# A change to a kernel

A Trainium2 kernel in raw Bass. Each change is traced through the code before it is run; then its result is given, and at the end why.

## The inputs

From the reference program:

~~~python
D_MODEL = 1024
BATCH = 1
SEQ = 2048
DEPTH = 2
DEC_BATCH = 8
DEC_SEQ = 1
PAST_LEN = 16384
PAGE_SIZE = 128
MIX_WIDTH = D_MODEL
GLA_WIDTH = MIX_WIDTH // 2
RET_WIDTH = MIX_WIDTH - GLA_WIDTH
GLA_HEADS = 4
GLA_DV = GLA_WIDTH // GLA_HEADS
GLA_DK = GLA_DV // 2
GLA_RANK = 16
GLA_GATE_TAU = 16.0
RET_HEADS = 4
RET_DV = RET_WIDTH // RET_HEADS
RET_DK = RET_DV // 2
IN_COLS = (2 * GLA_HEADS * GLA_DK + 2 * GLA_WIDTH + GLA_RANK
           + 2 * RET_HEADS * RET_DK + 2 * RET_WIDTH)
CHUNK = 64
ROPE_BASE = 10000.0
EPS = 1e-6
GN_EPS = 1e-5
kernel_name = 'hymba_gla_retnet_hybrid_step'
F32 = jnp.float32
_drawn_inputs = setup_inputs
def setup_inputs(seed: int = 0) -> dict:
    key = jax.random.key(seed)
    ks = jax.random.split(key, 14)
    nrm = jax.random.normal
    return {
        'x_prompt': nrm(ks[0], (BATCH, SEQ, D_MODEL), F32),
        'x_sample': nrm(ks[1], (DEC_BATCH, DEC_SEQ, D_MODEL), F32),
        'state_gla': nrm(ks[2], (DEPTH, DEC_BATCH, GLA_HEADS, GLA_DK, GLA_DV), F32),
        'state_ret': nrm(ks[3], (DEPTH, DEC_BATCH, RET_HEADS, RET_DK, RET_DV), F32),
        'norm_w': 1.0 + 0.05 * nrm(ks[4], (DEPTH, D_MODEL), F32),
        'w_in': nrm(ks[5], (DEPTH, D_MODEL, IN_COLS), F32) * D_MODEL ** -0.5,
        'gla_w2': nrm(ks[6], (DEPTH, GLA_RANK, GLA_HEADS * GLA_DK), F32) * GLA_RANK ** -0.5,
        'gla_b': 0.1 * nrm(ks[7], (DEPTH, GLA_HEADS * GLA_DK), F32),
        'gla_norm_w': 1.0 + 0.05 * nrm(ks[8], (DEPTH, GLA_DV), F32),
        'ret_norm_w': 1.0 + 0.05 * nrm(ks[9], (DEPTH, RET_WIDTH), F32),
        'ret_norm_b': 0.02 * nrm(ks[10], (DEPTH, RET_WIDTH), F32),
        'w_out': nrm(ks[11], (DEPTH, MIX_WIDTH, D_MODEL), F32) * MIX_WIDTH ** -0.5,
        'final_norm_w': 1.0 + 0.05 * nrm(ks[12], (D_MODEL,), F32),
    }
def setup_inputs(seed=0):
    import zlib
    import numpy as np
    out = dict(_drawn_inputs(seed))
    spreads = {}
    factors = {'ret_norm_b': 5.104}
    for name, (base, spread) in spreads.items():
        noise = np.random.default_rng([zlib.crc32(name.encode()), seed]).standard_normal(out[name].shape)
        drawn = base * np.exp(spread * noise) if base else spread * noise
        out[name] = __import__('jax').numpy.asarray(drawn.astype(out[name].dtype))
    for name, factor in factors.items():
        out[name] = (out[name] * factor).astype(out[name].dtype)
    return out
~~~

## The kernel

This version passes the check below. Parts that the changes do not touch are left out, as marked.

~~~python
import itertools
from contextlib import ExitStack
import numpy as np
import concourse.bass as bass
from concourse import mybir
D, SEQ, DEPTH, DECB, PAST = 1024, 2048, 2, 8, 16384
HEADS, DK, DV, RANK = 4, 64, 128, 16
EPS, GN_EPS, TAU, ROPE_BASE = 1e-6, 1e-5, 16.0, 10000.0
TOK = 128
BLK = 512
TPB = BLK // TOK
NBLK = SEQ // BLK
KT = D // 128
GATE = KT * RANK
SLOTS = 33
RING = 3
AHEAD = 2
Z_BANK = "SSXSSX"
Z_READ = (5, 9, 13, 17, 21, 25)
HALVES = 2 * (SLOTS - 1)
STAGES = 8
V_H, V_LA, V_QR, V_QG = 1, 2, 6, 7
V_SP, V_SS = (8, 10), (9, 15)
V_SV, V_SN, V_SO = (13, 21), (16, 22), (17, 23)
V_MIX = 25
V_X0, V_X1, V_MS, V_NV, V_LAST = 26, 27, 31, 32, 34
MID = TOK // 2 - 1
class Count:
    def __init__(self, sem, per, base=0):
        self.sem, self.per, self.base = sem, per, base
    def at(self, n, k):
        return n * self.per + (self.base + k)
def build(nc, d):
    f32, f32r, u8 = mybir.dt.float32, mybir.dt.float32r, mybir.dt.uint8
    ALU, ACT = mybir.AluOpType, mybir.ActivationFunctionType
    ctx = ExitStack()
    with ctx:
        def sb(name, shape, dt=f32):
            return ctx.enter_context(nc.sbuf_tensor(name, shape, dt))
        def sem(name):
            return ctx.enter_context(nc.semaphore(name))
# ... lines 42 to 51 left out
        v_n = region[:, 2048:4096].rearrange("p (t n) -> p t n", t=TPB)
# ... lines 53 to 67 left out
        k_n = sb("k_n", [128, TPB, 256])
        a_ret = tmp[:, 1, :].rearrange("p (h n) -> p h n", h=HEADS)
        a_gla = sb("a_gla", [128, HEADS, TOK])
        s_ret = sb("s_ret", [128, 256])
        s_gla = sb("s_gla", [128, 256])
        s_mid = sb("s_mid", [128, 256])
# ... lines 74 to 90 left out
        small = sb("small", [128, 16])
# ... lines 92 to 121 left out
        bank = [ctx.enter_context(nc.psum_tensor(f"bank{i}", [128, 512], f32)) for i in range(8)]
        P, ATT, OB, ST, X = bank[0:4], bank[4], bank[5], bank[6], bank[7]
        SC = (ATT[:, 0:256], OB[:, 0:256])
        OUT = (ATT[:, 256:512], OB[:, 256:512])
# ... lines 126 to 136 left out
        att_ps, o_ps, st_ps, mt_ps = (Count(sem(n), 8) for n in ("att_ps", "o_ps", "st_ps", "mt_ps"))
        ht_ps = Count(sem("ht_ps"), 8)
        lr_sb, gate_l, ex_sb, em_sb, ex_one = Count(sem("lr_sb"), 1), Count(sem("gate_l"), 6), Count(sem("ex_sb"), 4), Count(sem("em_sb"), 2), Count(sem("ex_one"), 2)
        k_raw, v_sb, g_tanh, o_sb = Count(sem("k_raw"), 2), Count(sem("v_sb"), 8), Count(sem("g_tanh"), 8), Count(sem("o_sb"), 8)
        m_aff, mhi_sb, hhi_sb, h_sb = Count(sem("m_aff"), 4), Count(sem("mhi_sb"), 8), Count(sem("hhi_sb"), 8), Count(sem("h_sb"), 8)
        la_sb, q_raw, rope_st, qk_gla = Count(sem("la_sb"), 2), Count(sem("q_raw"), 2), Count(sem("rope_st"), 16), Count(sem("qk_gla"), 4)
        att_sb, sret_sb = Count(sem("att_sb"), 8), Count(sem("sret_sb"), 4)
        sgla_sb, cc_sb = Count(sem("sgla_sb"), 9), Count(sem("cc_sb"), 1)
# ... lines 145 to 157 left out
        def apart():
            c = next(columns)
            nc.vector.memset(spare[:, c:c + 1], 0.0)
        def buffer(h):
            return h % HALVES % RING if h // HALVES % NBLK == 1 and h % HALVES < 48 else h % STAGES
        def stage(h):
            i = buffer(h)
            if i == STAGES - 1:
                return v_row[:, 0:512]
            return w_stage[:, i, :] if i < RING else ss_row[:, 512 * (i - RING):512 * (i - RING) + 512]
        def used(j):
            return j // (SLOTS - 1) * SLOTS + j % (SLOTS - 1) + 2 + RING
        def in_decode(h):
            kind, j = h // HALVES % NBLK, h % HALVES // 2 + 1
            return kind == 0 and j <= 24 or kind == 1 and j > 24
# ... lines 173 to 185 left out
        def split_hi(act, h):
            if h >= DEPTH * NBLK * HALVES:
                return
            act.wait_ge(w_loaded[h % RING], (h // RING + 1) * 16)
            if h % 2 == 0 and h // 2 >= RING:
                act.wait_ge(slot_used, used(h // 2 - RING))
            c = slice(512 * (h % 2), 512 * (h % 2) + 512)
            nc.scalar.activation(w_hi[:, h // 2 % RING, c], stage(h), ACT.Copy).then_inc(hi_done, 1)
        def split_lo(pool, h):
            if h >= DEPTH * NBLK * HALVES:
                return
            pool.wait_ge(hi_done, h + 1)
            r, c = h // 2 % RING, slice(512 * (h % 2), 512 * (h % 2) + 512)
            pool.tensor_tensor(w_lo[:, r, c], stage(h), w_hi[:, r, c].bitcast(f32), ALU.subtract).then_inc(lo_done, 1)
        def blocks(l, body):
            for b in range(NBLK):
                body(l, l * NBLK + b, min(b, 2))
        def wait_bank(eng, n, u, j):
            if j < 3:
                eng.wait_ge(proj.sem, proj.at(n, 3 * u + j + 1))
            else:
                eng.wait_ge(slot_used, n * SLOTS + (4 * u + 5 + RING))
        def tile_stats(vec, buf, t, halves=(0, 1)):
            for s in halves:
                i = vec.bn_stats(xbn[:, t, 6 * s:6 * s + 6], buf[:, t, 512 * s:512 * s + 512])
            return i
        def mean_square(vec, count, n):
            vec.wait_ge(count.sem, count.at(n, 1))
            apart()
            for t in range(TPB):
                i = vec.bn_aggr(xagg[:, t, :], xbn[:, t, :])
            i.then_inc(count.sem, 1)
            vec.wait_ge(count.sem, count.at(n, 2))
            vec.tensor_tensor(xms[:, :], xagg[:, :, 0], xagg[:, :, 0], ALU.mult).then_inc(count.sem, 1)
            vec.wait_ge(count.sem, count.at(n, 3))
            vec.scalar_tensor_tensor(xvar[:, :], xms[:, :], EPS, xagg[:, :, 1], ALU.add, ALU.add).then_inc(count.sem, 1)
        def next_stats(vec, m, first=False):
            if not first:
                vec.wait_ge(x_in.sem, x_in.at(m, 64))
            for t in range(TPB):
                if first:
                    vec.wait_ge(x_first[t], 16)
                i = tile_stats(vec, xn, t)
            i.then_inc(xstat.sem, 1)
            mean_square(vec, xstat, m)
        def next_norm(vec, m):
            vec.wait_ge(rstd_x.sem, rstd_x.at(m, 1))
            for t in range(TPB):
                i = vec.tensor_scalar(xn[:, t, :], xn[:, t, :], xrs[:, t:t + 1], None, ALU.mult)
            i.then_inc(xn_sb.sem, 1)
        def next_hi(act, m, k):
            if k == 0:
                act.wait_ge(nw_in.sem, nw_in.at(m, 16))
            act.wait_ge(ht_ps.sem, ht_ps.at(m, k + 1))
            h4 = xn[:, :, 128 * k:128 * k + 128]
            nc.scalar.activation(h4, (X if k % 2 == 0 else ATT)[:, :].rearrange("p (t n) -> p t n", t=TPB), ACT.Copy, scale=nw[:, k:k + 1]).then_inc(h_sb.sem, 1)
            act.wait_ge(h_sb.sem, h_sb.at(m, k + 1))
            nc.scalar.activation(h_hi[:, k, :].rearrange("p (t n) -> p t n", t=TPB), h4, ACT.Copy).then_inc(hhi_sb.sem, 1)
        def next_lo(vec, m, k):
            vec.wait_ge(hhi_sb.sem, hhi_sb.at(m, k + 1))
            p4 = [a[:, k, :].rearrange("p (t n) -> p t n", t=TPB) for a in (h_lo, h_hi)]
            vec.tensor_tensor(p4[0], xn[:, :, 128 * k:128 * k + 128], p4[1].bitcast(f32), ALU.subtract).then_inc(hlo_sb.sem, 1)
        def next_transpose(pe, m, k):
            if k == 0:
                pe.wait_ge(xn_sb.sem, xn_sb.at(m, 1))
            dst = X if k % 2 == 0 else ATT
            if k >= 2:
                pe.wait_ge(h_sb.sem, h_sb.at(m, k - 1))
            for t in range(TPB):
                i = pe.transpose(dst[:, TOK * t:TOK * t + TOK], xn[:, t, 128 * k:128 * k + 128], ident[:, :])
            i.then_inc(ht_ps.sem, 1)
        block = ctx.enter_context(nc.Block())
        @block.sync
        def _(sp):
            def window(n, w):
                sp.wait_ge(slot_used, n * SLOTS + (w + RING))
            def load_next(m, t):
                src = d["x_prompt"] if m < NBLK or m == DEPTH * NBLK else d["acts"]
                if src is d["acts"]:
                    sp.wait_ge(stored.sem, stored.at(m - NBLK + 1, 0))
                c = m % NBLK * BLK + t * TOK
                sp.dma_start(xn[:, t, :], src[c:c + TOK, :]).then_inc(x_in.sem if m > 0 else x_first[t], 16)
            def load_nw(m):
                sp.dma_start(nw[:, :], d["nw_all"][m, :, :]).then_inc(nw_in.sem, 16)
            def store_out(n, t):
                l, b = n // NBLK, n % NBLK
                rows = slice(b * BLK + t * TOK, b * BLK + t * TOK + TOK)
                if l < DEPTH - 1:
                    sp.wait_ge(y_add.sem, y_add.at(n, 4 + t + 1))
                    sp.dma_start(d["acts"][rows, :], y_t[:, t, :]).then_inc(stored.sem, 16)
                else:
                    if t < 2:
                        sp.wait_ge(yn_sb.sem, yn_sb.at(b, t + 1))
                    else:
                        sp.wait_ge(yw_sb.sem, yw_sb.at(b, 2 * t - 2))
                    sp.dma_start(d["y_prompt"][rows, :], yn[:, t, :]).then_inc(stored.sem, 16)
            def load_par(l):
                sp.dma_start(par[:, :], d["par"][l, :, :]).then_inc(par_in, 16)
                sp.dma_start(w2b[:, :], d["w2b"][l, :, :]).then_inc(par_in, 16)
                sp.dma_start(wg[:, :, :], d["wg"][l, :, :, :]).then_inc(par_in, 16)
            def load_states(l, name):
                for i in range(2):
                    sp.dma_start(ss[:, i, :, :], d[name][l * 2 + i, :, :, :]).then_inc(state_in, 16)
            def save_states(l, name):
                for i in range(2):
                    sp.dma_start(d[name][l * 2 + i, :, :, :], ss[:, i, :, :]).then_inc(state_out, 16)
            def save_v(l, g):
                sp.wait_ge(z_sb.sem, z_sb.at(l, 2 + 3 * g))
                sp.dma_start(d["v_s"][2 * l + g, :, :], z_v).then_inc(v_out, 16)
            def load_v(l, g):
                sp.wait_ge(v_out, 16 * (2 * l + g + 1))
                for p in range(2):
                    for hh in range(2):
                        r = 32 * (2 * p + hh)
                        sp.dma_start(v_b[p][64 * hh:64 * hh + 64, :, :], d["v_s"][2 * l + g, r:r + DECB, :].unsqueeze(0).to_broadcast([64, DECB, DV])).then_inc(v_in.sem, 16)
# ... lines 301 to 303 left out
            for dst, name in ((ident, "ident"), (xs, "x_sample"), (cum, "cum"), (rmask, "rmask"), (kdec, "kdec"), (qdec, "qdec"),
                              (small, "small"), (gsum, "gsum"), (fin4, "fin4"), (bias_row, "bias_row")):
                sp.dma_start(dst[:], d[name]).then_inc(const_in, 16)
            load_par(0)
            for n in range(DEPTH * NBLK):
# ... lines 309 to 324 left out
                    if b == 1:
                        if w == 3:
                            sp.wait_ge(lo_done, n * HALVES)
                            load_states(l, "state_ret")
                        if w == 8:
                            sp.wait_ge(stored.sem, stored.at(n, 0))
                            load_v(l, 0)
                        if w == 9:
                            sp.wait_ge(s_v.sem, s_v.at(l, V_SS[0]))
                            save_states(l, "ret_s")
                            load_v(l, 1)
                            sp.wait_ge(state_out, l * 64 + 32)
                            sp.wait_ge(so_ps.sem, so_ps.at(l, 1))
                            load_states(l, "state_gla")
                        if w == 19:
                            sp.wait_ge(s_v.sem, s_v.at(l, V_SS[1]))
                            save_states(l, "gla_s")
                if b == 0:
                    save_v(l, 0)
                if b == NBLK - 1 and l < DEPTH - 1:
                    sp.wait_ge(gate_x.sem, gate_x.at(n, 2))
                    sp.wait_ge(s_v.sem, s_v.at(l, V_LAST))
                    load_par(l + 1)
                sp.wait_ge(st_ps.sem, st_ps.at(n, 8))
                src = d["x_prompt"] if l == 0 else d["acts"]
                if b == 1:
                    sp.wait_ge(s_v.sem, s_v.at(l, V_SS[1]))
                for t in range(TPB):
                    window(n, 25 + t)
                    sp.dma_start(y_t[:, t, :], src[b * BLK + t * TOK:b * BLK + t * TOK + TOK, :]).then_inc(res_in.sem, 16)
                if b == 0:
                    save_v(l, 1)
                sp.wait_ge(sgla_sb.sem, sgla_sb.at(n, 9))
                if l == DEPTH - 1:
                    sp.dma_start(fin_w, d["fin_w"]).then_inc(fin_in.sem, 16)
                if b == NBLK - 1:
                    sp.wait_ge(sret_sb.sem, sret_sb.at(n, 4))
                    sp.dma_start(d["ret_p"][l, :, :], s_ret[:, :]).then_inc(st_saved, 16)
                    sp.wait_ge(sgla_sb.sem, sgla_sb.at(n, 9))
                    sp.dma_start(d["gla_p"][l, :, :], s_gla[:, :]).then_inc(st_saved, 16)
                if n == (DEPTH - 1) * NBLK + 2:
                    sp.wait_ge(s_v.sem, s_v.at(l, V_LAST))
                    sp.dma_start(d["y_sample"], xsn[:, :]).then_inc(fin_out, 16)
            for t in range(TPB):
                store_out(DEPTH * NBLK - 1, t)
            sp.wait_ge(x_in.sem, x_in.at(DEPTH * NBLK, 64))
            sp.wait_ge(nw_in.sem, nw_in.at(DEPTH * NBLK, 16))
            sp.wait_ge(fin_out, 16)
            sp.wait_ge(st_saved, 16 * 2 * DEPTH + 32)
# ... lines 374 to 376 left out
        def _(pool):
# ... lines 378 to 385 left out
            def rsqrt(dst, src, s):
                pool.tensor_tensor(dst, src, half[0:dst.shape[0], 0:dst.shape[-1]], ALU.pow).then_inc(s, 1)
            def final_weight(n, i):
                b, t, c = n % NBLK, 2 + i // 2, slice(512 * (i % 2), 512 * (i % 2) + 512)
                pool.wait_ge(ya_sb.sem, ya_sb.at(b, i // 2 + 1))
                pool.wait_ge(fin_in.sem, fin_in.at(b, 16))
                pool.tensor_tensor(yn[:, t, c], yn[:, t, c], fin_w[:, c], ALU.mult).then_inc(yw_sb.sem, 1)
# ... lines 393 to 433 left out
        def _(pe):
            pe.wait_ge(const_in, 160)
            def sample_sum(l):
                pe.wait_ge(s_v.sem, s_v.at(l, V_MS - V_LAST))
                if l > 0:
                    pe.wait_ge(o_sb.sem, o_sb.at((l - 1) * NBLK + 2, 4))
                pe.matmul((ATT if l > 0 else ST)[:, 0:2], gsum[:, :], sms[:, :], start=True, stop=True).then_inc(xsum_ps.sem, 1)
            sample_sum(0)
            for k in range(KT):
                next_transpose(pe, 0, k)
            for l in range(DEPTH):
                def body(l, n, kind):
                    def hT_slot0():
# ... lines 447 to 451 left out
                        for k in range(KT):
                            r = slice(32 * (k % 4), 32 * (k % 4) + 32)
                            i = pe.matmul(ATT[r, :].rearrange("p (t n) -> p t n", t=TPB), wg[:, k, :], xn[:, :, 128 * k:128 * k + 128], start=(k < 4), stop=(k >= 4))
                        i.then_inc(slot_used, 1)
# ... lines 456 to 460 left out
                    def sample_transposed(l):
                        pe.wait_ge(s_v.sem, s_v.at(l, 0))
                        for c in range(2):
                            i = pe.transpose(ST[:, 128 * c:128 * c + 128], xsn[:, 128 * c:128 * c + 128], ident[:, :])
                        i.then_inc(xs_t.sem, 1)
                    def unit_slot(u, s):
# ... lines 467 to 511 left out
                    def free_sample_bank(u):
                        if u == 1:
                            pe.wait_ge(z_sb.sem, z_sb.at(l, 1))
                        elif u == 2:
                            pe.wait_ge(kn_sb.sem, kn_sb.at(n, 2))
                        elif u == 3:
                            pe.wait_ge(sret_sb.sem, sret_sb.at(n, 4))
                        elif u == 4:
                            pe.wait_ge(z_sb.sem, z_sb.at(l, 4))
                        elif u == 5:
                            pe.wait_ge(kn_sb.sem, kn_sb.at(n, 4))
                    def z_transposed(dst, u):
                        pe.wait_ge(z_sb.sem, z_sb.at(l, u + 1))
                        pe.transpose(dst, z_u, ident[:, :]).then_inc(zt_ps.sem, 1)
                    def sample_outputs(g):
                        if g == 0:
                            pe.wait_ge(kn_sb.sem, kn_sb.at(n, 2))
                        else:
                            pe.wait_ge(sret_sb.sem, sret_sb.at(n, 4))
                        pe.wait_ge(s_v.sem, s_v.at(l, V_SS[g]))
                        for p in range(2):
                            for t in range(DECB):
                                c, r = 128 * (2 * p + t // 4), 32 * (t % 4)
                                i = pe.matmul((X, ST)[g][r:r + 2, c:c + 128], q_s[:, g, p, t, :], ss[:, p, t, :], start=True, stop=True)
                        i.then_inc(so_ps.sem, 1)
                    def sample_outputs_t(g):
                        pe.wait_ge(s_v.sem, s_v.at(l, V_SN[g]))
                        pe.wait_ge(kn_sb.sem, kn_sb.at(n, 4)) if g else pe.wait_ge(o_sb.sem, o_sb.at(n, 4))
                        for c in range(4):
                            i = pe.transpose((ATT, X)[g][:, 128 * c:128 * c + 128], o_d[:, 128 * c:128 * c + 128], ident[:, :])
                        i.then_inc(ot_ps.sem, 1)
                    def sample_work(w):
                        if kind == 0:
                            if w == 2:
                                pe.wait_ge(lrs_sb.sem, lrs_sb.at(l, 1))
                                for q in range(2):
                                    i = pe.matmul(X[:, 144 + 8 * q:152 + 8 * q], w2b[0:32, 128 * q:128 * q + 128], lr_s[:, :], start=True, stop=True)
                                i.then_inc(gx_ps.sem, 1)
                            if w == 6:
# ... lines 551 to 570 left out
                    def free_bank(u, q):
# ... lines 572 to 575 left out
                        elif u == 2:
                            pe.wait_ge(v_sb.sem, v_sb.at(n, q + 1))
                        elif u == 3:
                            pe.wait_ge(g_silu.sem, g_silu.at(n, q + 1))
                        elif u == 4:
                            pe.wait_ge(qk_gla.sem, qk_gla.at(n, q + 1))
                        elif u == 5:
                            pe.wait_ge(v_sb.sem, v_sb.at(n, 4 + q + 1))
                        elif u == 6:
                            pe.wait_ge(g_silu.sem, g_silu.at(n, 4 + q + 1))
# ... lines 586 to 607 left out
                    def scores(g, t):
                        tile = slice(TOK * t, TOK * t + TOK)
                        if g == 0 and t == 0:
                            pe.wait_ge(rope_st.sem, rope_st.at(n, 16))
                            pe.wait_ge(em_sb.sem, em_sb.at(n, 2))
                        if t == 0:
                            pe.wait_ge(kn_sb.sem, kn_sb.at(n, 2 * g + 2))
                        else:
                            pe.wait_ge(att_sb.sem, att_sb.at(n, 4 * g + t))
                        for p in range(2):
                            for hh in range(2):
                                r = slice(64 * hh, 64 * hh + 64)
                                i = pe.matmul(SC[hh][:, 128 * p:128 * p + 128], k_t[r, p, tile], q_t[r, p, tile], start=True, stop=True)
                        i.then_inc(att_ps.sem, 1)
                    def outputs(g, t):
                        tile = slice(TOK * t, TOK * t + TOK)
                        a, s = (a_ret, s_ret) if g == 0 else (a_gla, s_mid)
                        pe.wait_ge(att_sb.sem, att_sb.at(n, 4 * g + t + 1))
                        pe.wait_ge(v_sb.sem, v_sb.at(n, 4 * g + t + 1))
                        if t == 0 and kind == 0:
                            pe.wait_ge(z_sb.sem, z_sb.at(l, 5 if g else 2))
                        if g + t > 0:
                            pe.wait_ge(o_sb.sem, o_sb.at(n, 4 * g + t))
                        if g == 0 and t > 0:
                            pe.wait_ge(sret_sb.sem, sret_sb.at(n, t))
                        if g == 1:
                            pe.wait_ge(sret_sb.sem, sret_sb.at(n, 4))
                            pe.wait_ge(sgla_sb.sem, sgla_sb.at(n, 1 + 2 * t))
                        for p in range(2):
                            for hh in range(2):
                                h, c = 2 * p + hh, slice(128 * p, 128 * p + 128)
                                pe.matmul(OUT[hh][:, c], a[:, h, :], v_n[:, t, 128 * h:128 * h + 128], start=(p == 0), stop=False, skip_group_check=True)
                        for p in range(2):
                            for hh in range(2):
                                r, c = slice(64 * hh, 64 * hh + 64), slice(128 * p, 128 * p + 128)
                                i = pe.matmul(OUT[hh][:, c], q_t[r, p, tile], s[r, c], start=False, stop=(p == 1), skip_group_check=True)
                        i.then_inc(o_ps.sem, 1)
                    def state_update(g, t):
                        if g == 1 and t == 0 and kind == 1:
                            pe.wait_ge(od_sb.sem, od_sb.at(l, 2))
                        for p in range(2):
                            for hh in range(2):
                                h, r = 2 * p + hh, slice(64 * hh, 64 * hh + 64)
                                i = pe.matmul(ST[r, 128 * p:128 * p + 128], k_n[:, t, 64 * h:64 * h + 64], v_n[:, t, 128 * h:128 * h + 128], start=True, stop=True)
                        i.then_inc(st_ps.sem, 1)
                    def mixed_t(g, t):
                        pe.wait_ge(normed.sem, normed.at(n, 4 * g + t + 1))
                        dst = X if g == 0 or t % 2 == 0 else ST
                        if g == 0:
                            pe.wait_ge(kn_sb.sem, kn_sb.at(n, 2)) if t == 0 else pe.wait_ge(m_aff.sem, m_aff.at(n, t))
                            if kind == 0:
                                pe.wait_ge(z_sb.sem, z_sb.at(l, 3))
                            if kind == 1:
                                pe.wait_ge(od_sb.sem, od_sb.at(l, 1))
                        elif t < 2:
                            pe.wait_ge(kn_sb.sem, kn_sb.at(n, 4))
                            pe.wait_ge(sgla_sb.sem, sgla_sb.at(n, 8))
                            if kind == 0:
                                pe.wait_ge(z_sb.sem, z_sb.at(l, 6))
                            if kind == 1:
                                pe.wait_ge(s_v.sem, s_v.at(l, V_SO[1]))
                        else:
                            pe.wait_ge(mix_sb.sem, mix_sb.at(n, 4 + t - 1))
                        for h in range(HEADS):
                            i = pe.transpose(dst[:, 128 * h:128 * h + 128], o_n[:, t, 128 * h:128 * h + 128], ident[:, :])
                        i.then_inc(mt_ps.sem, 1)
                    hT_slot0()
                    sample_work(0)
                    for w in range(1, SLOTS):
# ... lines 677 to 680 left out
                        if w == 1:
                            for hf, dst in ((0, ATT), (1, OB)):
                                if hf == 0:
                                    pe.wait_ge(lr_sb.sem, lr_sb.at(n, 1))
                                elif kind == 2:
                                    pe.wait_ge(s_v.sem, s_v.at(l, V_X1))
                                for t2 in range(2):
                                    t = 2 * hf + t2
                                    i = pe.matmul(dst[:, 256 * t2:256 * t2 + 256], lr_t[:, TOK * t:TOK * t + TOK], w2b[:, :], start=True, stop=True)
                                i.then_inc(gate_x.sem, 1)
                        if w == 4:
                            for p, dst in ((0, ATT), (1, OB)):
                                pe.wait_ge(la_sb.sem, la_sb.at(n, 2))
                                for t in range(TPB):
                                    i = pe.matmul(dst[:, TOK * t:TOK * t + TOK], la[:, t, 128 * p:128 * p + 128], cum[:, :], start=True, stop=True)
                                i.then_inc(cum_b.sem, 1)
                        if w in (7, 19):
                            keys_natural(w // 19)
                        for g, first in ((0, 8), (1, 20)):
                            t = w - first
                            if 1 <= t <= TPB:
                                outputs(g, t - 1)
                            if 0 <= t < TPB:
                                scores(g, t)
                            if 1 <= t <= TPB:
                                state_update(g, t - 1)
                        if 13 <= w < 17:
                            mixed_t(0, w - 13)
                        if w in (25, 26):
                            mixed_t(1, 2 * (w - 25))
                            mixed_t(1, 2 * (w - 25) + 1)
                        if 27 <= w < 31:
                            for k in (2 * (w - 27), 2 * (w - 27) + 1):
                                if k == 0:
                                    pe.wait_ge(mix_sb.sem, mix_sb.at(n, 7))
                                if k == 1:
                                    pe.wait_ge(att_sb.sem, att_sb.at(n, 8))
                                    if kind == 0:
                                        pe.wait_ge(zt_sb.sem, zt_sb.at(l, 4))
                                next_transpose(pe, n + 1, k)
                        if w == 31 and n % NBLK == NBLK - 1 and l < DEPTH - 1:
                            pe.wait_ge(mix_sb.sem, mix_sb.at(n, 8))
                            sample_transposed(l + 1)
                        sample_work(w)
                blocks(l, body)
        @block.scalar
        def _(act):
            def final_scale(n):
                act.wait_ge(y_add.sem, y_add.at(n, 8))
                act.wait_ge(rstd_y.sem, rstd_y.at(n % NBLK, 1))
                for t in (2, 3):
                    nc.scalar.activation(yn[:, t, :], y_t[:, t, :], ACT.Copy, scale=yrs[:, t:t + 1]).then_inc(ya_sb.sem, 1)
# ... lines 733 to 740 left out
            for l in range(DEPTH):
                def body(l, n, kind):
                    def z_out(w):
                        u = Z_READ.index(w)
                        if u in (2, 3, 5):
                            act.wait_ge(zt_ps.sem, zt_ps.at(l, {2: 1, 3: 2, 5: 3}[u]))
                        elif u == 4:
                            act.wait_ge(v_out, l * 32 + 16)
                        act.wait_ge(slot_used, n * SLOTS + (w + RING))
                        dst = z_v if u in (1, 4) else z_u
                        nc.scalar.activation(dst, (ST if Z_BANK[u] == "S" else X)[:, 0:128], ACT.Copy).then_inc(z_sb.sem, 1)
                    def sample_work(w):
                        if kind == 1 and w in (12, 18):
                            act.wait_ge(so_ps.sem, so_ps.at(l, 1 + w // 18))
                            act.wait_ge(ot_ps.sem, ot_ps.at(l, 1)) if w == 18 else act.wait_ge(v_out, l * 32 + 32)
                            nc.scalar.activation(o_d[:, :], (X, ST)[w // 18][:, :], ACT.Copy).then_inc(od_sb.sem, 1)
                        if kind != 0:
                            return
# ... lines 759 to 781 left out
                    for w in range(SLOTS):
# ... lines 783 to 792 left out
                        if w in (9, 21):
# ... lines 794 to 796 left out
                            for q in range(4):
                                wait_bank(act, n, 1 + 3 * g, q)
                                nc.scalar.activation(v_n[:, q, :], P[q][:, :], ACT.Copy).then_inc(v_sb.sem, 1)
                        if w in (13, 25):
                            g = w // 25
# ... lines 802 to 831 left out
                        for g, first in ((0, 10), (1, 22)):
                            t = w - first
                            if 0 <= t < TPB:
                                if g == 0 and t == 0 and n > NBLK * (DEPTH - 1):
                                    act.wait_ge(stored.sem, stored.at(n, 0))
                                act.wait_ge(o_ps.sem, o_ps.at(n, 4 * g + t + 1))
                                if t < TPB - 1:
                                    act.wait_ge(att_sb.sem, att_sb.at(n, 4 * g + t + 2))
# ... lines 840 to 862 left out
        def _(vec):
# ... lines 864 to 866 left out
            def step(i):
                i.then_inc(s_v.sem, 1)
            def sample_stats(l):
                step(vec.bn_stats(sbn[:, :], xs[:, :]))
                vec.wait_ge(s_v.sem, s_v.at(l, V_X1 + 1 - V_LAST))
                apart()
                step(vec.bn_aggr(sagg[:, :], sbn[:, :]))
                vec.wait_ge(s_v.sem, s_v.at(l, V_X1 + 2 - V_LAST))
                step(vec.tensor_tensor(smsq[:, :], sagg[:, 0:1], sagg[:, 0:1], ALU.mult))
                vec.wait_ge(s_v.sem, s_v.at(l, V_X1 + 3 - V_LAST))
                step(vec.tensor_tensor(sms[:, 0:1], smsq[:, :], sagg[:, 1:2], ALU.add))
            def sample_mean(l):
                vec.wait_ge(xsum_ps.sem, xsum_ps.at(l, 1))
                step(vec.tensor_scalar(svar[:, :], (ATT if l > 0 else ST)[:, 0:1], EPS, None, ALU.add))
            def sample_norm(l):
                vec.wait_ge(s_p.sem, s_p.at(l, 0))
                step(vec.tensor_scalar(xsn[:, :], xs[:, :], srs[:, :], None, ALU.mult))
                if l < DEPTH:
                    step(vec.memset(spare[:, 30:31], 0.0))
                else:
                    vec.wait_ge(s_v.sem, s_v.at(l, -1))
                    step(vec.tensor_tensor(xsn[:, :], xsn[:, :], fin4[:, :], ALU.mult))
# ... lines 889 to 898 left out
            for l in range(DEPTH):
                def body(l, n, kind):
                    def done(k):
                        vec.wait_ge(s_v.sem, s_v.at(l, k))
                    def sample_start(l):
                        vec.wait_ge(par_in, l * 48 + 48)
                        vec.wait_ge(xs_t.sem, xs_t.at(l, 1))
                        step(vec.tensor_tensor(hs[:, :, 0:8], ST[:, 0:256].rearrange("p (k b) -> p k b", b=32)[:, :, 0:8],
                                               par[:, 0:8].unsqueeze(2).to_broadcast([128, 8, 8]), ALU.mult))
                        vec.tensor_scalar(parh[:, :], par[:, 8:17], 0.5, None, ALU.mult)
                    def clear_states():
                        vec.wait_ge(st_saved, l * 32 + 32)
                        vec.memset(s_ret[:, :], 0.0)
                        vec.memset(s_gla[:, :], 0.0)
                    def sample_gate():
                        vec.wait_ge(gl_s.sem, gl_s.at(l, 3))
                        step(vec.scalar_tensor_tensor(al[:, :], X[:, 144:160], 0.0, gt[:, :], ALU.min, ALU.subtract))
# ... lines 916 to 930 left out
                    def sample_q_gla():
                        vec.wait_ge(zt_sb.sem, zt_sb.at(l, 3))
                        for hh in range(2):
                            r = slice(64 * hh, 64 * hh + 64)
                            vec.tensor_scalar(q_s[r, 1, :, :, hh], z_t[r, 8:10, :], DK ** -0.5, None, ALU.mult)
                        step(vec.tensor_copy(k_s[:, 1, :, :], z_t[:, 10:12, :]))
                    def sample_product(g):
                        vec.wait_ge(v_in.sem, v_in.at(l, 64 * g + 64))
                        for p in range(2):
                            i = vec.tensor_tensor(v_b[p], v_b[p], k_s[:, g, p, :].unsqueeze(2).to_broadcast([128, DECB, DV]), ALU.mult)
                        step(i)
                    def sample_state_ret():
                        done(V_SP[0])
                        vec.wait_ge(state_in, l * 64 + 32)
                        for p in range(2):
                            i = vec.scalar_tensor_tensor(ss[:, p, :, :], ss[:, p, :, :], small[:, 4 + p:5 + p], v_b[p], ALU.mult, ALU.add)
                        step(i)
                    def sample_decay_gla():
                        vec.wait_ge(state_in, l * 64 + 64)
                        vec.wait_ge(al_s.sem, al_s.at(l, 1))
                        s2 = ss[:, :, :, :].rearrange("p i b n -> p (i b) n")
                        step(vec.tensor_tensor(s2, s2, al[:, :].unsqueeze(2).to_broadcast([128, 16, 128]), ALU.mult))
                    def sample_state_gla():
                        done(V_SS[1] - 1)
                        for p in range(2):
                            i = vec.tensor_tensor(ss[:, p, :, :], ss[:, p, :, :], v_b[p], ALU.add)
                        step(i)
                    def sample_moments(g):
# ... lines 959 to 969 left out
                        if g == 0:
                            step(vec.tensor_scalar(ovar[:, :], oagg[:, :, 1], GN_EPS, None, ALU.add))
                        else:
                            step(vec.tensor_tensor(osq[:, :], oagg[:, :, 0], oagg[:, :, 0], ALU.mult))
                            done(first + 2)
                            step(vec.scalar_tensor_tensor(ovar[:, :], osq[:, :], EPS, oagg[:, :, 1], ALU.add, ALU.add))
                    def sample_normed(g):
                        vec.wait_ge(s_p.sem, s_p.at(l, g + 1))
                        for c in range(4):
                            oc = o_d[:, 128 * c:128 * c + 128]
                            if g == 0:
                                i = vec.tensor_scalar(oc, oc, oagg[:, c, 0:1], ors[:, c:c + 1], ALU.subtract, ALU.mult)
                            else:
                                i = vec.tensor_scalar(oc, oc, ors[:, c:c + 1], None, ALU.mult)
                        step(i)
                    def sample_affine(g):
                        vec.wait_ge(ot_ps.sem, ot_ps.at(l, g + 1))
                        src = (ATT, X)[g][:, :].rearrange("p (i a j r) -> p i a j r", i=2, a=2, j=4)
                        dst = o_s[:, 32 * g:32 * g + 32].rearrange("p (i h a j) -> p i h a j", i=2, h=2, a=2)
                        for i in range(2):
                            for hh in range(2):
                                h = 2 * i + hh
                                if g == 0:
                                    x = vec.tensor_scalar(dst[:, i, hh, :, :], src[:, i, :, :, hh], parh[:, 1 + h:2 + h], parh[:, 5 + h:6 + h], ALU.mult, ALU.add)
                                else:
                                    x = vec.tensor_scalar(dst[:, i, hh, :, :], src[:, i, :, :, hh], parh[:, 0:1], None, ALU.mult)
                        step(x)
                    def sample_mixed():
                        vec.wait_ge(tg_s.sem, tg_s.at(l, 2))
                        for g in range(2):
                            sv = sg_s[:, 32 * g:32 * g + 32].rearrange("p (a b) -> p a b", b=8)
                            i = vec.scalar_tensor_tensor(sv, sv, 1.0, z_t[:, 4 + 8 * g:8 + 8 * g, :], ALU.add, ALU.mult)
                        step(i)
                        done(V_MIX - 1)
                        for g in range(2):
                            c = slice(32 * g, 32 * g + 32)
                            i = vec.tensor_tensor(ms[:, 4 - 4 * g:8 - 4 * g, 0:8], o_s[:, c].rearrange("p (a b) -> p a b", b=8), sg_s[:, c].rearrange("p (a b) -> p a b", b=8), ALU.mult)
                        step(i)
                    def sample_residual(u):
                        vec.wait_ge(slot_used, n * SLOTS + (4 * (6 + u) + 5 + RING))
                        c = slice(128 * u, 128 * u + 128)
                        step(vec.tensor_tensor(xs[:, c], OB[:, 0:128], xs[:, c], ALU.add))
                    def sample_work(w):
                        if kind == 0:
# ... lines 1014 to 1047 left out
                                sample_mean(l + 1)
                    def keys(g):
                        for hf, src in ((0, X), (1, ATT)):
                            vec.wait_ge(kn_ps.sem, kn_ps.at(n, 2 * g + hf + 1))
                            dst = k_n[:, 2 * hf:2 * hf + 2, :]
                            if g == 0:
                                vec.tensor_tensor(dst.rearrange("p t (h n) -> p t h n", h=HEADS), src[:, :].rearrange("p (t h n) -> p t h n", t=2, h=HEADS),
                                                  kdec[:, :].unsqueeze(1).unsqueeze(3).to_broadcast([128, 2, HEADS, DK]), ALU.mult).then_inc(kn_sb.sem, 1)
                            else:
                                vec.tensor_copy(dst, src[:, :].rearrange("p (t n) -> p t n", t=2)).then_inc(kn_sb.sem, 1)
                    def scores(g, t):
                        vec.wait_ge(att_ps.sem, att_ps.at(n, 4 * g + t + 1))
                        if g == 1:
                            apart()
                        for hh in range(2):
                            a3 = SC[hh].rearrange("p (i n) -> p i n", i=2)
                            if g == 0:
                                m3 = rmask[:, :].rearrange("p (i h n) -> p i h n", i=2, h=2)[:, :, hh, :]
                                i = vec.tensor_tensor(a_ret.rearrange("p (i h) n -> p i h n", h=2)[:, :, hh, :], a3, m3, ALU.mult)
                            else:
                                i = vec.copy_predicated(a_gla[:, :, :].rearrange("p (i h) n -> p i h n", h=2)[:, :, hh, :],
                                                        gmask[:, :].unsqueeze(1).to_broadcast([128, 2, TOK]), a3)
                        i.then_inc(att_sb.sem, 1)
                    def state(g, t):
                        vec.wait_ge(st_ps.sem, st_ps.at(n, 4 * g + t + 1))
                        if g == 0:
                            if t > 0:
                                vec.wait_ge(sret_sb.sem, sret_sb.at(n, t))
                            for p in range(2):
                                c = slice(128 * p, 128 * p + 128)
                                i = vec.scalar_tensor_tensor(s_ret[:, c], s_ret[:, c], small[:, 6 + p:7 + p], ST[:, c], ALU.mult, ALU.add)
                            i.then_inc(sret_sb.sem, 1)
                            return
                        vec.wait_ge(sgla_sb.sem, sgla_sb.at(n, 1 + 2 * t))
                        vec.tensor_tensor(s_gla[:, :], ST[:, 0:256], s_mid[:, :], ALU.add).then_inc(sgla_sb.sem, 1)
                        vec.wait_ge(sgla_sb.sem, sgla_sb.at(n, 2 + 2 * t))
                        for p in range(2):
                            c = slice(128 * p, 128 * p + 128)
                            if t < TPB - 1:
                                i = vec.tensor_scalar(s_mid[:, c], s_gla[:, c], cc[:, p, t:t + 1], None, ALU.mult)
                            else:
                                i = vec.tensor_scalar(s_gla[:, c], s_gla[:, c], ex[:, p, 0, BLK - 1:BLK], None, ALU.mult)
                        i.then_inc(sgla_sb.sem, 1)
                    def stats(g, t):
                        z, base = t % 2, 3 * t if g == 0 else 12 + 4 * t
                        vec.wait_ge(o_sb.sem, o_sb.at(n, 4 * g + t + 1))
                        for h in range(HEADS):
                            i = vec.bn_stats(bns[:, z, h, :], o_n[:, t, 128 * h:128 * h + 128])
                        i.then_inc(ostat.sem, 1)
                        vec.wait_ge(ostat.sem, ostat.at(n, base + 1))
                        apart()
                        for h in range(HEADS):
                            i = vec.bn_aggr(agg[:, z, h, :], bns[:, z, h, :])
                        i.then_inc(ostat.sem, 1)
                        vec.wait_ge(ostat.sem, ostat.at(n, base + 2))
                        if g == 0:
                            vec.tensor_scalar(var[:, z, :], agg[:, z, :, 1], GN_EPS, None, ALU.add).then_inc(ostat.sem, 1)
                        else:
                            vec.tensor_tensor(msq[:, z, :], agg[:, z, :, 0], agg[:, z, :, 0], ALU.mult).then_inc(ostat.sem, 1)
                            vec.wait_ge(ostat.sem, ostat.at(n, base + 3))
                            vec.scalar_tensor_tensor(var[:, z, :], msq[:, z, :], EPS, agg[:, z, :, 1], ALU.add, ALU.add).then_inc(ostat.sem, 1)
                    def norm(g, t):
                        z = t % 2
                        vec.wait_ge(rstd_o.sem, rstd_o.at(n, 4 * g + t + 1))
                        for h in range(HEADS):
                            oh = o_n[:, t, 128 * h:128 * h + 128]
                            if g == 0:
                                i = vec.tensor_scalar(oh, oh, agg[:, z, h, 0:1], rstd[:, z, h:h + 1], ALU.subtract, ALU.mult)
                            else:
                                i = vec.tensor_scalar(oh, oh, rstd[:, z, h:h + 1], None, ALU.mult)
                        i.then_inc(normed.sem, 1)
                    def silu(g):
                        for q in range(4):
                            vec.wait_ge(g_tanh.sem, g_tanh.at(n, 4 * g + q + 1))
                            vec.scalar_tensor_tensor(g_t[:, q, :], g_t[:, q, :], 1.0, P[q][:, :], ALU.add, ALU.mult).then_inc(g_silu.sem, 1)
                    def mixed(g, t):
                        gate = g_t[:, :, TOK * t:TOK * t + TOK]
# ... lines 1125 to 1130 left out
                        else:
# ... lines 1132 to 1134 left out
                            vec.wait_ge(mlo_sb.sem, mlo_sb.at(n, 4 + t - 1 if t >= 2 else 4))
                            src = (X if t % 2 == 0 else ST)[:, :].rearrange("p (h n) -> p h n", h=HEADS)
                            vec.scalar_tensor_tensor(dst, src, parh[:, 0:1], gate, ALU.mult, ALU.mult).then_inc(mix_sb.sem, 1)
                            tile = slice(TOK * t, TOK * t + TOK)
                            vec.wait_ge(mix_sb.sem, mix_sb.at(n, 4 + t + 1))
                            vec.tensor_copy(m_hi[:, 0:4, tile], dst).then_inc(mhi_sb.sem, 1)
                            vec.wait_ge(mhi_sb.sem, mhi_sb.at(n, 4 + t + 1))
                            vec.tensor_tensor(m_lo[:, 0:4, tile], dst, m_hi[:, 0:4, tile].bitcast(f32), ALU.subtract).then_inc(mlo_sb.sem, 1)
                    def rotate():
# ... lines 1144 to 1154 left out
                        for i_ in (2, 3, 0, 1):
# ... lines 1156 to 1168 left out
                            vec.wait_ge(rope_st.sem, rope_st.at(n, c + 3))
                            vec.tensor_tensor(buf, buf, r_tmp[:, :], ALU.add).then_inc(rope_st.sem, 1)
                            c += 4
                    if n == 0:
                        sample_start(l)
                    for w in range(1, SLOTS):
# ... lines 1175 to 1183 left out
                        if w == 8:
# ... lines 1185 to 1189 left out
                            for p in range(2):
                                c = slice(128 * p, 128 * p + 128)
                                i = vec.tensor_scalar(s_mid[:, c], s_gla[:, c], em[:, 0, p, 0:1], None, ALU.mult)
                            i.then_inc(sgla_sb.sem, 1)
                        if w == 13:
                            silu(0)
# ... lines 1196 to 1227 left out
                        if w == 29:
                            for q in range(4):
                                vec.wait_ge(res_in.sem, res_in.at(n, 64))
                                wait_bank(vec, n, 6, q)
                                vec.tensor_tensor(y_t[:, q, 0:512], P[q][:, :], y_t[:, q, 0:512], ALU.add).then_inc(y_add.sem, 1)
                        if 28 <= w < 32:
                            next_lo(vec, n + 1, 2 * (w - 28))
# ... lines 1235 to 1242 left out
                    for q in range(4):
                        wait_bank(vec, n, 7, q)
                        vec.tensor_tensor(y_t[:, q, 512:1024], P[q][:, :], y_t[:, q, 512:1024], ALU.add).then_inc(y_add.sem, 1)
                        if q > 0 and l == DEPTH - 1:
                            vec.wait_ge(y_add.sem, y_add.at(n, 4 + q))
# ... lines 1248 to 1269 left out
    def tables(pos):
        ang = (pos.astype(np.float32)[None, :] * freq[:, None]).astype(np.float32).astype(np.float64)
        return np.cos(ang), np.sin(ang) * sign[:, None]
# ... lines 1273 to 1276 left out
    small = np.zeros((128, 16), np.float32)
# ... lines 1278 to 1284 left out
def kernel(x_prompt, x_sample, state_gla, state_ret, norm_w, w_in, gla_w2, gla_b,
# ... lines 1286 to 1318 left out
    def state_in(s, order):
        s = s[:, :, :, order, :].reshape(DEPTH, DECB, 2, 2, 64, DV)
        return np.ascontiguousarray(s.transpose(0, 2, 3, 4, 1, 5).reshape(DEPTH * 2, 128, DECB, DV))
    rope, qdec, small, gamma = rotary_tables()
# ... lines 1323 to 1329 left out
    def by_group(a):
        out = np.zeros((4, 32, 2, 128), np.float32)
        out[:, :DECB] = a.reshape(DECB, 2, 4, 128).transpose(2, 0, 1, 3)
        return out.reshape(128, 256)
# ... lines 1334 to 1343 left out
    for name, a in ins.items():
        arrays["in_" + name] = np.ascontiguousarray(a)
        d[name] = nc.dram_tensor("in_" + name, a.shape, mybir.dt.from_np(a.dtype), kind="ExternalInput").ap()
    for name, shape in outs.items():
        kind = "Internal" if name in ("acts", "v_s") else "ExternalOutput"
        d[name] = nc.dram_tensor("out_" + name, shape, mybir.dt.float32, kind=kind).ap()
# ... lines 1350 to 1352 left out
    def prompt_state(a, order):
        a = a.reshape(DEPTH, 2, 64, 2, DV)
        a = np.stack([a[:, h % 2, :, h // 2, :] for h in range(HEADS)], axis=1)
        return a[:, None, :, order, :]
    def sample_state(a, order):
        a = a.reshape(DEPTH, 2, 2, 64, DECB, DV).transpose(0, 4, 1, 2, 3, 5).reshape(DEPTH, DECB, HEADS, 64, DV)
        return a[:, :, :, order, :]
# ... lines 1360 to 1364 left out
~~~

## The check

Each version is built for the chip and then run in the instruction-level simulator with its race detector on. The run must end, and the outputs must be finite and agree with the reference within bounds. A version can fail by a data race, a semaphore race, a deadlock, NaN or inf, wrong values, a read of memory that it has not written, or a refusal by the build. The simulator fills memory that was never written with NaN and refuses most reads of bytes that still belong to an earlier tile.

## Change 1, to the kernel above

~~~diff
--- before.py
+++ after.py
@@ -645,10 +645,11 @@
                     def state_update(g, t):
                         if g == 1 and t == 0 and kind == 1:
                             pe.wait_ge(od_sb.sem, od_sb.at(l, 2))
+                        pe.wait_ge(v_sb.sem, v_sb.at(n, 4 * g + t + 1))
                         for p in range(2):
                             for hh in range(2):
-                                h, r = 2 * p + hh, slice(64 * hh, 64 * hh + 64)
-                                i = pe.matmul(ST[r, 128 * p:128 * p + 128], k_n[:, t, 64 * h:64 * h + 64], v_n[:, t, 128 * h:128 * h + 128], start=True, stop=True)
+                                h, r, c = 2 * p + hh, slice(64 * hh, 64 * hh + 64), 256 * (t % 2) + 128 * p
+                                i = pe.matmul(ST[r, c:c + 128], k_n[:, t, 64 * h:64 * h + 64], v_n[:, t, 128 * h:128 * h + 128], start=True, stop=True)
                         i.then_inc(st_ps.sem, 1)
                     def mixed_t(g, t):
                         pe.wait_ge(normed.sem, normed.at(n, 4 * g + t + 1))
@@ -702,8 +703,9 @@
                                 outputs(g, t - 1)
                             if 0 <= t < TPB:
                                 scores(g, t)
-                            if 1 <= t <= TPB:
+                            if t in (1, 3):
                                 state_update(g, t - 1)
+                                state_update(g, t)
                         if 13 <= w < 17:
                             mixed_t(0, w - 13)
                         if w in (25, 26):
@@ -1069,17 +1071,18 @@
                                                         gmask[:, :].unsqueeze(1).to_broadcast([128, 2, TOK]), a3)
                         i.then_inc(att_sb.sem, 1)
                     def state(g, t):
-                        vec.wait_ge(st_ps.sem, st_ps.at(n, 4 * g + t + 1))
+                        vec.wait_ge(st_ps.sem, st_ps.at(n, 4 * g + t // 2 * 2 + 2))
+                        st = ST[:, 256 * (t % 2):256 * (t % 2) + 256]
                         if g == 0:
                             if t > 0:
                                 vec.wait_ge(sret_sb.sem, sret_sb.at(n, t))
                             for p in range(2):
                                 c = slice(128 * p, 128 * p + 128)
-                                i = vec.scalar_tensor_tensor(s_ret[:, c], s_ret[:, c], small[:, 6 + p:7 + p], ST[:, c], ALU.mult, ALU.add)
+                                i = vec.scalar_tensor_tensor(s_ret[:, c], s_ret[:, c], small[:, 6 + p:7 + p], st[:, c], ALU.mult, ALU.add)
                             i.then_inc(sret_sb.sem, 1)
                             return
                         vec.wait_ge(sgla_sb.sem, sgla_sb.at(n, 1 + 2 * t))
-                        vec.tensor_tensor(s_gla[:, :], ST[:, 0:256], s_mid[:, :], ALU.add).then_inc(sgla_sb.sem, 1)
+                        vec.tensor_tensor(s_gla[:, :], st, s_mid[:, :], ALU.add).then_inc(sgla_sb.sem, 1)
                         vec.wait_ge(sgla_sb.sem, sgla_sb.at(n, 2 + 2 * t))
                         for p in range(2):
                             c = slice(128 * p, 128 * p + 128)
~~~

### Trace

1. Hunks in order.
   - Hunk 1, `state_update`: adds a wait on `v_sb` at `4*g+t+1` and moves the output in `ST` to column `256*(t%2)+128*p`.
   - Hunk 2, PE loop: the updates run in pairs at t = 1 and t = 3, i.e. w = 9, 11 for g = 0 and w = 21, 23 for g = 1.
   - Hunk 3, vector `state`: waits `st_ps` at `4*g + t//2*2 + 2` and reads `st = ST[:, 256*(t%2):...+256]`, in both the retention and the GLA form.

2. Coverage and counts. At w = 9 the PE issues updates 0 and 1, and at w = 11 updates 2 and 3. At w = 21 and 23 it does the same for g = 1. That is eight increments of `st_ps` per block, matching `Count(..., 8)`. The vector waits are 2, 2, 4, 4 for g = 0 and 6, 6, 8, 8 for g = 1. Each names the end of the pair that holds its tile, so both halves of the bank are complete before either is read.

3. Columns and flags. For t = 0, p = 0, 1 the matmuls write 0:128 and 128:256. For t = 1 they write 256:384 and 384:512. The output is 128 columns of fp32 inside the 512-column bank. Slice `st[:, c]` with c = 0:128 and 128:256 gives the same columns back. Rows are 0:64 and 64:128, as before. Every matmul is a complete `start=True, stop=True` group. By the Trainium skill's PSUM page `first_mm` clears bits over the bank and quadrants but no data, so update 1 cannot damage update 0.

4. Can update 2 overwrite update 0, or collide in the bank, before the vector engine has read it? At w = 11 `outputs(0, 2)` comes first, with `pe.wait_ge(sret_sb.sem, sret_sb.at(n, t))`, t = 2. Count 2 means states 0 and 1 are both done. For g = 1 at w = 23 the wait is `sgla_sb.at(n, 1 + 2 * t)` = 5. The counts are 1 for the first `s_mid`, 2 and 3 for state 0, 4 and 5 for state 1. Both reads of `ST` lie behind it. At w = 21 `outputs(1, 0)` waits `sret_sb` 4, so all retention reads are finished. The bank is never written and read together.

5. Does a cycle appear? At w = 10 `outputs(0, 1)` needs `sret_sb` 1. State 0 now needs `st_ps` 2, issued at w = 9, so it can run. At w = 12 `outputs(0, 3)` needs `sret_sb` 3, and state 2 needs `st_ps` 4, issued at w = 11. For g = 1, w = 22 needs `sgla_sb` 3 with `st_ps` 6 from w = 21, and w = 24 needs 7 with `st_ps` 8 from w = 23. The pair at w = 9 stands behind `scores(0, 1)`, which waits only `att_sb` 1, and update 0 stood there before too. No vector wait asks for a later PE item than before within its own pair.

6. The new `v_sb` wait. Update 1 at w = 9 wants count 2, and update 3 at w = 11 wants 4. The scalar engine does all four copies at its w = 9. `wait_bank(act, n, 1, q)` asks `proj` 4, 5, 6 and, for q = 3, `slot_used` at 12 + n*SLOTS. By `used(j)` the offset is RING, slot 0 gives one and slot 1 the second, so 12 means slots 0 to 8. At w = 21 the unit is 4, and its fourth bank asks for slots up to 20. All are issued before w = 9 and w = 21. The setup at lines 794 to 796 is left out. `v_n[:, 1]` and `v_n[:, 3]` are therefore written before the early updates read them, and `k_n` is whole because `scores(g, 0)` waited `kn_sb` at `2 * g + 2`.

7. Did anything rely on the last update following the last output? Before the change `st_ps` 4 and 8 came after `outputs(g, 3)`. Now they come one slot earlier, at w = 11 and 23, while `outputs(g, 3)` stays at w = 12 and 24. For `v_n` at g = 1, the scalar copies at w = 21 wait for unit 4's projections, slots 17 and later. The Trainium skill's TensorE page says MATMULs complete in program order, so `outputs(0, 3)` is past. `keys(1)` writes `k_n` after `kn_ps` from w = 19, which is also past.

8. The printed waiter on `st_ps` 8 is sync: `sp.wait_ge(st_ps.sem, st_ps.at(n, 8))`, followed by loads of `y_t[:, t, :]` behind `window(n, 25 + t)`. Could a load overwrite something `outputs(1, 3)` still reads? `window(n, 25)` asks for slots up to 24, and the increment of slot 24 may precede `outputs(1, 3)` in that slot (`unit_slot` is partly left out). So `y_t[:, 0]` can now load while that output runs.

9. What `y_t` shares is in the omitted declarations. `y_t` has 4 × 1024 columns and `v_n` is `region[:, 2048:4096]`. If `y_t` is `region` from 0, `v_n[:, 3]` lies at 3584:4096, inside `y_t[:, 3]`. That load waits `window(n, 28)`, slots up to 27, and slot 27 is issued after w = 24, so PE order covers it. `y_t[:, 2]` holds `v_n[:, 0:2]`, last read by the updates at w = 21, and is safe.

10. The remaining danger is `q_t` at 0:1024. In block b = 1 sync adds `sp.wait_ge(s_v.sem, s_v.at(l, V_SS[1]))` before the same loads, and `load_v` waits `stored` at n before filling `v_b`. Two `v_b` tiles of 8 × 128 columns make 2048, and both waits suggest that `v_b` occupies the first half of `y_t`. `v_b` is live from w = 8 of b = 1, when `q_t` is also live, so `q_t` could not share those bytes. This is inference from the waits, since the declarations are not printed.

11. Other users of `ST` columns 256:512.
    - `sample_outputs(1)` writes across all 512 columns after `sret_sb` 4, and update (1, 0) waits `od_sb` 2, which frees it.
    - `mixed_t(1, 1)` writes `ST` after `sgla_sb` 8, the add of state 3, the last `ST` read.
    - Sample projections in kind 0 use 0:128 and are read before `z_sb` 2 and 5, which `outputs(g, 0)` awaits.
    - `sample_transposed` runs at w = 31.
    - The destinations of `z_transposed` are chosen in `sample_work`, partly left out.

12. Operands. `st` as a plain [128, 256] fp32 PSUM view is the only PSUM input of the `tensor_tensor`; `s_mid` is in SBUF. In the retention form `s_ret` and the scalar in `small` are in SBUF too. One PSUM tensor input is allowed on VectorE.

13. Weighing. The bank halves, the counts and the reuse of `ST` all close on printed waits. The riskiest new access is the load of `y_t[:, 0]`, possible while `outputs(1, 3)` runs. For `v_n`, `window(n, 25 + t)` closes it at t = 3. For `q_t` it rests on the inferred sharing with `v_b`. A data race there is the main alternative. The forecast is that the version passes.

Verdict before the run: it passes the check (chance of passing: 75 in 100).

### Result

The version failed with a data race.

~~~text
RaceCondition: Single-core race (core 0)
WRITE(s_ret) without proper synchronization with prior op READ(s_ret) which is PE instruction #519, but this WRITE is only synchronized with PE instructions through #514.
Prior Instruction I-2345 :  PE Matmult out=[dt.float32@bank4_set+256:[[512, 128], [1, 128]]] in=[dt.float32@s_ret_set:[[256, 64], [1, 128]], dt.float32@region_set+384:[[9216, 64], [1, 128]]] start_tensor_calc=False stop_tensor_calc=False tile_size=(64, 128) tile_position=(0, 0) 
Current Instruction I-15812 : DVE TensorScalarPtr wait:S[sret_sb]>=3 out=[dt.float32@s_ret_set:[[256, 128], [1, 128]]] in=[dt.float32@s_ret_set:[[256, 128], [1, 128]], dt.float32@small_set+6:[[16, 128], [1, 1]], dt.float32@bank6_set+256:[[512, 128], [1, 128]]] op0=AluOpType.mult reverse0=False op1=AluOpType.add reverse1=False apply_transpose=False is_tensor_scalar_addr=False is_scalar_tensor_tensor=True is_tensor_tensor_scan=False negate_second_output=False 
~~~

## Trying a fix

The message sets a VectorE write of `s_ret`, waiting `sret_sb` 3 and reading bank 6 at +256, against PE #519, which reads `s_ret` and `region` +384. These are `state(0, 3)` and `outputs(0, 3)`, tile 384:512 of `q_t`; the write is ordered only through #514. Formerly `st_ps` 4 followed that output. Now `if t in (1, 3)` issues update 3 at w = 11, before the output at w = 12, so `st_ps` no longer proves the old state was read. `state(0, 1)`, and `state(1, 1)` rewriting `s_mid`, have the same slip. The repair must make each state wait for its own output: `o_ps` at `4 * g + t + 1`, keeping paired updates. Sync's `st_ps` 8 lost the same guarantee before loading `y_t`, which likely shares `region`; it needs `o_ps` 8.

~~~diff
--- before.py
+++ after.py
@@ -347,4 +347,5 @@
                     load_par(l + 1)
                 sp.wait_ge(st_ps.sem, st_ps.at(n, 8))
+                sp.wait_ge(o_ps.sem, o_ps.at(n, 8))
                 src = d["x_prompt"] if l == 0 else d["acts"]
                 if b == 1:
@@ -1073,4 +1074,5 @@
                     def state(g, t):
                         vec.wait_ge(st_ps.sem, st_ps.at(n, 4 * g + t // 2 * 2 + 2))
+                        vec.wait_ge(o_ps.sem, o_ps.at(n, 4 * g + t + 1))
                         st = ST[:, 256 * (t % 2):256 * (t % 2) + 256]
                         if g == 0:
~~~

`o_ps` rises on the last matmul of each output, so the waits put every rewrite of `s_ret` and `s_mid` behind its reader. They ask for nothing later than the original `st_ps` waits did, so no cycle should appear, and no count changes. Sync regains its order after `outputs(1, 3)`. What remains is a left-out use of `ST` columns 256:512, such as a destination of `z_transposed`, or a left-out waiter on `st_ps`. Passing is likely. Chance of passing: 82 in 100.

The patched version passed the check.

The run bears out that the `o_ps` waits cure the fault. For t = 0 and 2 the wait adds nothing, since the paired update already follows that output. For `state(1, 3)`, which writes only `s_gla`, it restores order that `s_mid` does not need. The pairs in `ST` stay. The sync hunk was not tested alone, and its shared `region` was a guess at left-out declarations. The patched version was not run on a chip.

## Why change 1 failed

Before the change, `state_update(g, t - 1)` followed `outputs(g, t - 1)` in the same slot. Matmuls complete in program order, as the Trainium skill's TensorE page states, so the update's count also covered that output's read.

Rule, from the code and the message: an in-place write of the carried state must wait for the output that reads the old state.

A chip could be harmed: `outputs(0, 3)` waits for `sret_sb` 3, which 4 also satisfies, so it can read a state that already includes tile 3.

The trace in hindsight. Step 7 asked the right question, "Did anything rely on the last update following the last output?", but answered it for `v_n` and `k_n` only. Step 4 likewise followed only the reuse of `ST`. No step listed what `state` writes and set it beside what `outputs` reads. Step 8 named sync as the printed waiter on `st_ps` 8, but `state(1, 2)` and `state(1, 3)` wait for that count too, and `state(0, 3)` waits for `st_ps` 4. The last sentence of step 5 is also wrong: `state(g, 0)` and `state(g, 2)` now wait for the second update of their pair, a later item than before. It is issued in the same slot, so no cycle follows.

The message names t = 3, though t = 1 has the same shape, with update 1 at w = 9 and output 1 at w = 10. The vector engine's `scores(0, 2)` wait likely covered it if it comes first, because the PE issues those scores after output 1. That order is in left-out lines.

Steps 8 to 10 raised the `y_t` load against `outputs(1, 3)` and dismissed it by inference; the message does place `q_t` in `region`. The patched version closes this possible hazard with `o_ps` 8, though no run shows that it raced. Step 9 also misplaced a read: `v_n[:, 1]` is last read by `outputs(1, 1)` at w = 22, not by the updates at w = 21; `window(n, 27)` still covers it. Step 13 then called the `y_t[:, 0]` load the riskiest new access, and so missed the write of `s_ret`.

To carry over. When a matmul that raises a semaphore moves ahead of other matmuls on the same queue, list every buffer that the semaphore's waiters write, including in-place state, and check that each earlier-covered read still has a wait.
